# A change to a kernel

A Trainium2 kernel in raw Bass. Each change is traced through the code before it is run; then its result is given, and at the end why.

## The inputs

From the reference program:

~~~python
D_MODEL = 1024
BATCH = 1
SEQ = 256
DEPTH = 2
N_A_LAYERS = DEPTH // 2
N_B_LAYERS = DEPTH - N_A_LAYERS
CHUNK = 128
A_EXPAND = 2
A_WIDTH = A_EXPAND * D_MODEL
A_GROUPS = 16
A_GROUP_DIM = A_WIDTH // A_GROUPS
HEAD_DIM = 64
N_Q_HEADS = D_MODEL // HEAD_DIM
N_KV_HEADS = max(1, N_Q_HEADS // 8)
Q_PER_KV = N_Q_HEADS // N_KV_HEADS
B_WIDTH = N_Q_HEADS * HEAD_DIM
KV_WIDTH = N_KV_HEADS * HEAD_DIM
WINDOW = 128
ROPE_THETA = 10000.0
EPS = 1e-5
N_MIXERS = 2
N_RET_LAYERS = (DEPTH + 1) // 2
N_MLA_LAYERS = DEPTH // 2
DN_ALPHA = (2.0 * DEPTH) ** 0.25
DN_BETA = (8.0 * DEPTH) ** -0.25
LN_EPS = 1e-5
ROPE_BASE = 10000.0
RET_HEADS = 4
RET_DK = D_MODEL // RET_HEADS
RET_DV = 2 * RET_DK
RET_HK = RET_HEADS * RET_DK
RET_HV = RET_HEADS * RET_DV
RET_IN = 2 * RET_HK + 2 * RET_HV
RET_CHUNK = 128
MLA_HEADS = 8
MLA_NOPE = 128
MLA_ROPE = 64
MLA_VDIM = 128
MLA_Q_RANK = 384
MLA_KV_RANK = 256
MLA_IN = MLA_Q_RANK + MLA_KV_RANK + MLA_ROPE
MLA_QBLOCK = 128
PEER_HEADS = 8
def setup_inputs(seed=0):
    out = dict(first_inputs(seed))
    for name, value in second_inputs(seed + 1).items():
        if name != "x":
            out[name + "_2"] = value
    return out
def setup_inputs(seed=0):
    import zlib
    import numpy as np
    out = dict(_drawn_inputs(seed))
    spreads = {}
    factors = {'a_norm_g': 5.345,
     'a_ln_g': 8.0,
     'a_ln_b': 8.0,
     'a_bs': 8.0,
     'kv_norm_g': 8.0,
     'b_kv': 4.573,
     'b_norm_g': 8.0,
     'b_bq': 8.0,
     'b_sinks': 3.894,
     'ret_gn_g_2': 8.0,
     'ret_gn_b_2': 8.0,
     'mla_q_norm_2': 8.0,
     'mla_kv_norm_2': 8.0,
     'peer_u_2': 2.94}
    for name, (base, spread) in spreads.items():
        noise = np.random.default_rng([zlib.crc32(name.encode()), seed]).standard_normal(out[name].shape)
        drawn = base * np.exp(spread * noise) if base else spread * noise
        out[name] = __import__('jax').numpy.asarray(drawn.astype(out[name].dtype))
    for name, factor in factors.items():
        out[name] = (out[name] * factor).astype(out[name].dtype)
    return out
~~~

## The kernel

This version passes the check below. Parts that the changes do not touch are left out, as marked.

~~~python
from contextlib import ExitStack
import numpy as np
import concourse.bass as bass
from concourse import mybir
P = 128
T = 256
NB = T // P
D = 1024
DC = D // P
W_A = 2048
RING = 2
SPLIT = 4
# ... lines 13 to 52 left out
X_STAGES = [
# ... lines 54 to 71 left out
X0, _ = first_index(X_STAGES)
# ... lines 73 to 94 left out
def build(nc, h_kept, slabs, x_in, cols_in, rows_in, ws_in, keys_in, pos_row, pos_col, rope_in, diff_in, out):
# ... lines 96 to 99 left out
    with ctx:
# ... lines 101 to 103 left out
        def sem(name):
            if name not in made:
                made[name] = ctx.enter_context(nc.semaphore(name))
            return made[name]
# ... lines 108 to 113 left out
        ring = [sb(f"ring{i}", [P, 2048]) for i in range(RING)]
        w_hi = sb("w_hi", [P, SPLIT, 1024], f32r)
        w_lo = sb("w_lo", [P, SPLIT, 1024], f32r)
# ... lines 117 to 131 left out
        rstd = sb("rstd", [P, 8])
# ... lines 133 to 158 left out
        xs = area(0, NB, D)
# ... lines 160 to 251 left out
        def pair_taken(l, m):
            return sem(f"pair_taken{l}_{m % 2}"), m // 2
# ... lines 254 to 262 left out
        slab_loaded = [[sem(f"slab_loaded{i}_{half}") for half in range(2)] for i in range(RING)]
        hi_ready = sem("hi_ready")
        split_ready = sem("split_ready")
# ... lines 266 to 288 left out
        def x_read(eng, stage, i=None):
            tiles = range(max(0, XTILES[stage] - 4), XTILES[stage]) if i is None else [i]
# ... lines 291 to 308 left out
                    eng.wait_ge(g_free[s % 4], tiles_before(s) + 1)
        R_a = area(29440, 4, 320)
        probsT = {"b": [flat(B_pT0)[:, 512 * i:512 * (i + 1)] for i in range(4)]
                       + [flat(B_pT1)[:, 512 * i:512 * (i + 1)] for i in range(8)],
                  "m": [flat(M_pT)[:, 512 * i:512 * (i + 1)] for i in range(MLA_H)]}
        @block.sync
        def _(sp):
# ... lines 316 to 325 stand in the diff
                        sp.wait_ge(split_ready, it * (2 * RING) + (2 * (j - RING) + half + 1))
                        load(j, half, slabs[bass.ds(it * RING + j, 1)].rearrange("a p n -> (a p) n"))
            for s in range(N_SLABS // RING * RING, N_SLABS):
                for half in range(2):
                    sp.wait_ge(split_ready, 2 * (s - RING) + half + 1)
                    load(s % RING, half, slabs[s])
            for i in range(2 * NB):
                b, half = i // 2, slice(i % 2 * 512, (i % 2 + 1) * 512)
                sp.wait_ge(sem("h_ffn1"), i + 1)
                sp.dma_start(out[b * P:(b + 1) * P, half], h[:, b, half]).then_inc(sem("out_stored"), 16)
            sp.wait_ge(sem("out_stored"), 16 * 2 * NB)
        @block.tensor
        def _(pe):
# ... lines 339 to 346 left out
            def half_ready(s, r, half):
                pe.wait_ge(split_ready, r * 8 + (2 * s + half + 1))
# ... lines 349 to 358 left out
            def wide_half(stage, g, p, half, src, blocks, parts=range(2)):
                q = 2 * ((SLAB0[stage] + g * WIDE[stage] + p) % 2) + half
                for i in parts:
                    c = 4 * p + 2 * half + i
                    for b in blocks:
                        last = triple(G[wide_slab(stage, g, b) % 4][:, :],
                                      [x[:, c, b * P:(b + 1) * P] for x in src],
                                      [x[:, q, i * 512:(i + 1) * 512] for x in (w_hi, w_lo)],
                                      c == 0, c == 4 * WIDE[stage] - 1)
                return last
            def project_wide(stage, src, ready=None, first=0, needed=lambda p, half: 2 * p + half + 1, following=None):
                per, groups = WIDE[stage], SLABS[stage] // WIDE[stage]
                def inputs_ready(g, p, half):
                    half_ready(SLAB0[stage] + g * per + p, 0, half)
                    if ready is not None:
                        pe.wait_ge(ready, needed(p, half))
                for g in range(first, groups):
# ... lines 376 to 378 left out
                    for p in range(per - 2 if tail else per):
                        for half in range(2):
                            inputs_ready(g, p, half)
                            wide_half(stage, g, p, half, src, range(NB)).then_inc(half_done, 1)
                    if tail:
                        for p in (per - 2, per - 1):
                            for half in range(2):
                                inputs_ready(g, p, half)
                                last = wide_half(stage, g, p, half, src, [0])
                        last.then_inc(sem(f"front_{stage}"), 1)
                        for p, half in ((per - 2, 0), (per - 2, 1), (per - 1, 0)):
                            wide_half(stage, g, p, half, src, [1]).then_inc(half_done, 1)
# ... lines 391 to 397 stand in the diff
                    for n, (c, part) in enumerate(chunks[half]):
                        if c % 4 == 0:
                            pe.wait_ge(sem(rounded), 2 * b + c // 4 + 1)
                        nc.tensor.matmul(out, hi[:, c, :], w_hi[:, 2 * (s % 2) + half, part],
                                         start=first and half == 0 and n == 0, stop=False, skip_group_check=True)
                def rest_of_weights(half, stop=False):
                    q = half_ready(s, 0, half)
                    for c, part in chunks[half]:
                        nc.tensor.matmul(out, hi[:, c, :], w_lo[:, q, part], start=False,
                                         stop=stop and (c, part) == chunks[half][-1], skip_group_check=True)
                def rest_of_activations(half):
                    for c, part in chunks[half]:
                        if c % 4 == 0:
                            rest(2 * b + c // 4)
                        last = nc.tensor.matmul(out, lo[:, c, :], w_hi[:, 2 * (s % 2) + half, part], start=False,
                                                stop=final and c == DC - 1 and transposed is None, skip_group_check=True)
                    if b == 1:
                        last.then_inc(half_done, 1)
                if transposed is not None:
                    for half in range(2):
                        rounded_parts(half)
                    rest_of_weights(0)
                    for half in range(2):
                        rest_of_activations(half)
                    transposed(0)
                    rest_of_weights(1, final)
                    transposed(1)
# ... lines 425 to 434 stand in the diff
                    for half in range(2):
                        rounded_parts(half)
                        rest_of_weights(half)
                        rest_of_activations(half)
            def lead_wide(stage, src, transpose_second, rounded, rest, by_slab=False):
                for p, b in ((0, 0), (0, 1), (1, 0), (1, 1)) if by_slab else ((0, 0), (1, 0), (0, 1), (1, 1)):
                    if p == 0:
                        bank_free(wide_slab(stage, 0, b), 0)
                    chunks = [[(4 * p + 2 * half + i, slice(i * 512, (i + 1) * 512)) for i in range(2)] for half in range(2)]
# ... lines 444 to 450 stand in the diff
                bank = G[s % 4]
                for half in range(2):
                    if half and between is not None:
                        between()
                    q = half_ready(s, r, half)
                    kh = (k + 1) // 2
                    for i in range(kh if half == 0 else k - kh):
                        c = half * kh + i
                        for a in range(2):
                            act = [x[:, c, a * P:(a + 1) * P] if rows else x[:, c, :] for x in src]
                            w = [x[:, q, i * 256:(i + 1) * 256] if rows else x[:, q, i * 256 + a * P:i * 256 + (a + 1) * P]
                                 for x in (w_hi, w_lo)]
# ... lines 463 to 465 left out
            def lead_rows(stage, src, transpose_second, rounded, rest):
                for b in range(NB):
                    for s in (SLAB0[stage], SLAB0[stage] + 1):
                        if b == 0:
                            bank_free(s, 0)
                        chunks = [[(4 * half + i, slice(i * T, (i + 1) * T)) for i in range(4)] for half in range(2)]
                        lead_part(s, G[s % 4][:, b * T:(b + 1) * T], b, chunks, src, rounded, rest, b == 0, True,
                                  transposed=transpose_second if b == 0 and s > SLAB0[stage] else None)
            def project_merged(l, m):
# ... lines 475 to 481 left out
                for half in range(2):
                    q = half_ready(s, 0, half)
                    parts = [(4 * half + i, a, slice(i * 256 + a * P, i * 256 + (a + 1) * P)) for i in range(4) for a in range(2)]
                    for c, a, w in parts:
                        nc.tensor.matmul(GG[pair][:, a, :], w_hi[:, q, w], hT_both[:, c, :, :].rearrange("p s t -> p (s t)"),
                                         start=c == 0, stop=False, skip_group_check=True)
                    for c, a, w in parts:
                        last = nc.tensor.matmul(GG[pair][:, a, 0:T], w_lo[:, q, w], hT_hi[:, c, :], start=False,
                                                stop=c == DC - 1, skip_group_check=True)
                    last.then_inc(half_done, 1)
            def project(stage, src, k, rows, count=None):
                s0, n = SLAB0[stage], SLABS[stage] if count is None else count
                for j, r in rounds(n):
                    project_slab(s0 + j, r, src, k, rows)
            def project_rows(stage, src, k):
                project(stage, src, k, True)
            def project_cols(stage, src, k):
                project(stage, src, k, False)
# ... lines 500 to 504 left out
            def transpose_rows(stage, src, chunks=DC, tiles=None):
                for i in range(XTILES[stage]) if tiles is None else tiles:
                    tile = x_begin(stage, i)
                    for a in range(min(2, chunks - 2 * i)):
# ... lines 509 to 513 left out
            def transpose_block(stage, src, ready, b, halves=(0, 1)):
                for i in halves:
                    pe.wait_ge(sem(ready), 2 * b + i + 1)
                    tile = x_begin(stage, 2 * b + i)
                    for c in range(4):
                        o = (4 * i + c) * P
                        last = nc.tensor.transpose(tile[:, c * P:(c + 1) * P], src[:, b, o:o + P], ident[:, :])
                    last.then_inc(x_full, 1)
            def keep_busy(bank, n):
                for _ in range(n):
# ... lines 524 to 530 left out
            def release_used():
                for stage, i in used:
                    pe.wait_ge(x_full, X0[stage] + i + 1)
                    pe.sem_inc(half_done, 1)
                used.clear()
            def attention(name, scores, transposes, values, between=None):
                for kind, k in attention_order(name):
                    stage = f"{name}_{kind}{k}"
                    if kind == "t":
                        if between is not None:
                            between(k, 0)
# ... lines 542 to 559 left out
                    elif kind == "v":
                        last = values(k, tile)
                    else:
                        for to, src in transposes(k):
                            last = nc.tensor.transpose(tile[:, to:to + P], src, ident[:, :])
                    last.then_inc(x_full, 1)
                    if kind == "t":
                        release_used()
                        if between is not None:
                            between(k, 1)
            hT = (hT_hi, hT_lo)
            cT = (M_cTh, M_cTl)
            def busy_at_start(n):
# ... lines 573 to 581 stand in the diff
            project_cols("a_u", hT, DC)
            pe.wait_ge(sem("vn_ready"), 1)
            pe.wait_ge(sem("ws_masked"), 8)
            for i in range(8):
                if i == 4:
                    project_slab(SLAB0["a_g"], 0, hT, DC, False)
                tile = x_begin("a_sv", i)
# ... lines 589 to 594 left out
            for n in range(1, SLABS["a_g"]):
                project_slab(SLAB0["a_g"] + n, 0, hT, DC, False)
            project_wide("a_out", (A_yh, A_yl), sem("a_y_ready"),
                         following=lambda: transpose_block("b_tr", xs, "xs_b", 0))
            lead_wide("b_q", hT, lambda i: transpose_block("b_tr", xs, "xs_b", 1, [i]), "rounded_b_tr",
                      lambda i: pe.wait_ge(sem("b_rest"), i + 1))
            project_wide("b_q", hT, first=1)
            x_read(pe, "b_tr")
            project_rows("b_kv", (hKV_hi, hKV_lo), DC)
            project_slab(SLAB0["b_g"], 0, hT, DC, False)
            def gate_chunk(n):
# ... lines 606 to 610 left out
                for a in range(2):
                    last = triple(G[s % 4][:, a * T:(a + 1) * T],
                                  [x[:, q, (c % 4) * 256 + a * P:(c % 4) * 256 + (a + 1) * P] for x in (w_hi, w_lo)],
                                  [x[:, c, :] for x in hT], c == 0 and a == 0, c == DC - 1)
# ... lines 615 to 698 left out
            def experts(l):
# ... lines 700 to 799 left out
                pe.sem_inc(half_done, 1)
# ... lines 801 to 816 left out
            def keys_values(n, tile):
                q = 2 * (SLAB0[f"m_kv{n // 4}"] % 2) + n // 2 % 2
                for a in range(2):
                    part = tile[:, a * T:(a + 1) * T]
                    for c in range(2):
                        w0 = (2 * (n % 2) + c) * T
                        first, final = (a, c) == (0, 0), c == 1
# ... lines 824 to 852 left out
            for j in range(SLABS["m_q"]):
                for half in range(2):
# ... lines 855 to 862 left out
                    for c in range(3):
                        for a in range(2):
                            o = tile[:, a * T:(a + 1) * T]
                            if j == 0:
                                last = triple(o, [x[:, 2 + c, a * P:(a + 1) * P] for x in cT],
                                              [x[:, q, c * T:(c + 1) * T] for x in (w_hi, w_lo)],
                                              c == 0 and a == 0, c == 2)
                            else:
                                last = triple(o, [x[:, q, c * T + a * P:c * T + (a + 1) * P] for x in (w_hi, w_lo)],
# ... lines 872 to 919 left out
            experts(1)
        @block.scalar
        def _(act):
            def row(dst, name, loaded="rows_loaded", a=0, n=None):
                n = ROWN[name] if n is None else n
                src = rows_in[0:1, ROW0[name] + a:ROW0[name] + a + n]
                act.dma_start(dst, src.broadcast_to([P, n])).then_inc(sem(loaded), 16)
# ... lines 927 to 934 stand in the diff
            row(R_invf, "invf_row", "pos_loaded")
            def split_half(s, half, r=0):
                j = s % 2
                act.wait_ge(slab_loaded[j][half], r * 32 + 16 * (s // 2 + 1))
                n = 2 * s + half - SPLIT
                if n >= 0:
                    act.wait_ge(half_done, r * 8 + (n + 1))
                n = columns_of(s)
                nc.scalar.activation(w_hi[:, 2 * j + half, 0:n], ring[j][:, half * 1024:half * 1024 + n],
                                     ACT.Copy).then_inc(hi_ready, 1)
            def split(s, r=0):
                for half in range(2):
                    split_half(s, half, r)
            def slabs_of(stage, first=0, count=None):
                count = SLABS[stage] if count is None else count
                s0 = SLAB0[stage] + first
                if count % 4 or count < 8:
                    for j in range(count):
                        yield j, first + j
                        if s0 + j + RING < N_SLABS:
                            split(s0 + j + RING)
                else:
                    with act.Fori(0, count // 4) as it:
                        for j in range(4):
                            yield j, it * 4 + (first + j)
                            split(s0 + j + RING, it)
            def only_split(stage, first=0, count=None):
                for _ in slabs_of(stage, first, count):
                    pass
            def root(name, n):
                act.wait_ge(sem(f"var_{name}"), 1)
                nc.scalar.activation(rstd[:, 0:n], rstd[:, 0:n], ACT.Sqrt).then_inc(sem(f"std_{name}"), 1)
            def root_block(name, b):
                act.wait_ge(sem(f"var_{name}"), b + 1)
                nc.scalar.activation(rstd[:, b:b + 1], rstd[:, b:b + 1], ACT.Sqrt).then_inc(sem(f"std_{name}"), 1)
# ... lines 970 to 972 left out
            def round_tile(stage, to, n, g=None, done=None, after=None):
                b, i = n // 2, n % 2
                tile, _ = x_tile(act, stage, n)
                if after is not None:
                    act.wait_ge(sem(after), n + 1)
                if g is None:
                    last = nc.scalar.activation(to[:, 4 * i:4 * i + 4, b * P:(b + 1) * P],
                                                tile[:, :].rearrange("p (c t) -> p c t", c=4), ACT.Copy)
                else:
                    for c in range(4):
                        last = nc.scalar.activation(to[:, 4 * i + c, b * P:(b + 1) * P], tile[:, c * P:(c + 1) * P],
                                                    ACT.Copy, scale=col(g, 4 * i + c))
# ... lines 985 to 1004 left out
            def round_T(stage, to, scale=None, tiles=4):
                for i in range(tiles):
                    tile, _ = x_tile(act, stage, i)
                    for dst, g in zip(to, scale or [None]):
# ... lines 1009 to 1011 left out
                        for a in range(min(2, dst.shape[1] - 2 * i)):
                            last = nc.scalar.activation(dst[:, 2 * i + a, :], tile[:, a * T:(a + 1) * T], ACT.Copy,
                                                        scale=col(g, 2 * i + a))
                    last.then_inc(sem(f"rounded_{stage}"), 1)
            def take_T(stage, dst, tiles=(0, 2)):
                for i in tiles:
                    tile, free = x_tile(act, stage, i)
                    nc.scalar.activation(flat(dst[:, 2 * i:2 * i + 2, :]), tile[:, :], ACT.Copy).then_inc(free, 1)
            def take_cols(stage, dst, func=ACT.Copy, every=1, first=0, count=None):
# ... lines 1021 to 1024 left out
            def take_wide(stage, dst, blocks, then={}, done=None):
                def take(g, b):
                    tile, free = w_tile(act, stage, g, b)
                    nc.scalar.activation(dst[:, b, g * 512:(g + 1) * 512], tile[:, :], ACT.Copy
                                         ).then_inc(sem(done) if done else free, 1)
                for j in range(SLABS[stage]):
                    if j % 2:
                        take(j // 2, 0)
                    elif j and 1 in blocks:
                        take(j // 2 - 1, 1)
                    if SLAB0[stage] + j + RING < N_SLABS:
                        split(SLAB0[stage] + j + RING)
# ... lines 1037 to 1040 left out
            def take_rows(stage, dst, every=1):
                for j, n in slabs_of(stage):
                    if j % every == 0:
                        tile, free = g_tile(act, stage, j, n)
                        nc.scalar.activation(dst[:, :, at(n, 256)], tile[:, :].rearrange("p (b n) -> p b n", b=NB),
                                             ACT.Copy).then_inc(free, 1)
            def attention(name, sinks, scale, round_to=None, then={}):
                for kind, k in attention_order(name):
                    stage = f"{name}_{kind}{k}"
                    if kind == "s":
# ... lines 1051 to 1056 left out
                        for u in range(n):
                            keys = s.shape[2]
                            last = nc.scalar.activation(s[:, u, :], tile[:, u * keys:(u + 1) * keys], ACT.Exp,
                                                        bias=negm[:, row + u:row + u + 1], scale=scale,
                                                        accum_out=rsum[:, row + u:row + u + 1])
                        last.then_inc(free, 1)
                    elif kind == "t":
                        tile, free = x_tile(act, stage, 0)
                        nc.scalar.activation(probsT[name][k], tile[:, :], ACT.Copy).then_inc(free, 1)
                    elif kind == "v" and round_to is not None:
                        tile, _ = x_tile(act, stage, 0)
                        nc.scalar.activation(flat(round_to[:, 2 * k:2 * k + 2, :]), tile[:, :], ACT.Copy
                                             ).then_inc(sem(f"rounded_{name}"), 1)
                    if (kind, k) in then:
                        then[kind, k]()
            root_block("a", 0)
# ... lines 1073 to 1087 stand in the diff
                act.wait_ge(sem("angles"), 1)
                nc.scalar.activation(sinT, R_a[:, 2, 0:T], ACT.Sin)
                nc.scalar.activation(cosT, R_a[:, 3, 0:T], ACT.Sin)
                nc.scalar.activation(rope_row[:, :, 1, :], R_a[:, 2, T:].rearrange("p (b f) -> p b f", b=NB), ACT.Sin)
                nc.scalar.activation(rope_row[:, :, 0, :], R_a[:, 3, T:].rearrange("p (b f) -> p b f", b=NB),
                                     ACT.Sin).then_inc(sem("rotary_ready"), 1)
            def decay_logs():
# ... lines 1095 to 1117 left out
            for i in range(8):
                s = SLAB0["a_g"] + i
                act.wait_ge(half_done, 2 * (s + 1))
                nc.scalar.activation(G[s % 4][:, :], G[s % 4][:, :], ACT.Silu).then_inc(sem("a_silu"), 1)
                if i < 7:
                    split(s + RING)
                act.wait_ge(sem("a_times"), i + 1)
                nc.scalar.activation(flat(A_yh[:, 2 * i:2 * i + 2, :]), G[s % 4][:, :], ACT.Copy
                                     ).then_inc(sem("a_rounded"), 1)
            split(SLAB0["a_g"] + 7 + RING)
            def keep_residual(b, g):
                s = wide_slab("a_out", g, b)
                act.wait_ge(sem("xs_b"), 2 * b + g + 1)
                nc.scalar.activation(h[:, b, g * 512:(g + 1) * 512], G[s % 4][:, :], ACT.Copy).then_inc(g_free[s % 4], 1)
# ... lines 1132 to 1139 left out
            split_half(SLAB0["b_q"] + RING, 0)
            round_tile("b_tr", hKV_hi, 0, "kv_g", "rounded_kv", "b_rest")
            split_half(SLAB0["b_q"] + RING, 1)
            round_tile("b_tr", hKV_hi, 1, "kv_g", "rounded_kv", "b_rest")
            split_half(SLAB0["b_q"] + 1 + RING, 0)
# ... lines 1145 to 1153 left out
            nc.scalar.activation(flat(B_kTo)[64:128, :], tile[64:128, :], ACT.Copy).then_inc(free, 1)
# ... lines 1155 to 1183 left out
            for i in range(8):
                tile, free = x_tile(act, "r_y", i)
                nc.scalar.activation(R_y[:, i % 2, (i // 2) * RET_DV:(i // 2 + 1) * RET_DV], tile[:, :],
                                     ACT.Copy).then_inc(free, 1)
# ... lines 1188 to 1197 left out
            def experts(l):
# ... lines 1199 to 1204 left out
                def take_query_columns():
                    for i in range(2):
                        tile, free = x_tile(act, f"p_qt{l}", i)
                        nc.scalar.activation(flat(K_q[:, 2 * i:2 * i + 2, :]), tile[:, :], ACT.Copy).then_inc(free, 1)
# ... lines 1209 to 1214 left out
                def copy_part(m):
# ... lines 1216 to 1218 left out
                    nc.scalar.activation(addend[:, :, :], parts_of(m)[1], ACT.Copy).then_inc(sem(f"part_copied{l}"), 1)
                for n in range(8):
# ... lines 1221 to 1226 left out
                    elif n < 2:
# ... lines 1228 to 1231 left out
                        act.sem_inc(free, 1)
                    else:
                        nc.scalar.activation(flat(K_q)[:, at(n, 512)], tile[:, :], ACT.Copy).then_inc(free, 1)
# ... lines 1235 to 1269 left out
                def hot1(x):
# ... lines 1271 to 1279 left out
                    nc.scalar.activation(hot[:, x % 3, :, :], hot[:, x % 3, :, :], ACT.Relu, bias=1.0,
                                         scale=-1.0).then_inc(sem(f"hot1_{l}"), 1)
# ... lines 1282 to 1300 left out
                for n in range(GATED + SPAN, 64):
                    if n == 63:
                        act.wait_ge(half_done, 2 * SLAB0[f"v{l}"] - 1)
                        x_read(act, f"p_w{l}")
                        for j in range(4):
                            nc.scalar.activation(hT_hi[:, j, :], big[:, at(j, T)], ACT.Copy).then_inc(sem(f"gated_hi{l}"), 1)
# ... lines 1307 to 1322 left out
            def round_latents(stage, i, chunks):
                tile, _ = x_tile(act, stage, i)
# ... lines 1325 to 1327 left out
            def latent_norm(name, r, a, z):
                act.wait_ge(sem(f"var_{name}"), 1)
                nc.scalar.activation(rstd[:, r:r + NB], rstd[:, r:r + NB], ACT.Sqrt).then_inc(sem(f"std_{name}"), 1)
# ... lines 1331 to 1334 left out
            def take_keys_values(stage, i, n):
                tile, free = x_tile(act, stage, i)
                if n % 2 == 0:
                    nc.scalar.activation(flat(M_kn[:, n:n + 2, :]), tile[:, :], ACT.Copy).then_inc(free, 1)
                else:
                    nc.scalar.activation(M_v[:, :, (n - 1) * P:(n + 1) * P], tile[:, :].rearrange("p (b n) -> p b n", b=NB),
                                         ACT.Copy).then_inc(free, 1)
# ... lines 1342 to 1344 left out
            for n in range(3):
                tile, free = g_tile(act, "m_in", n, n)
                nc.scalar.activation(M_c[:, :, at(n, 256)], tile[:, :].rearrange("p (b n) -> p b n", b=NB),
                                     ACT.Copy).then_inc(free, 1)
# ... lines 1349 to 1367 left out
            nc.scalar.activation(M_krTo[64:128, :], tile[64:128, 0:T], ACT.Copy).then_inc(free, 1)
            for i in range(4):
                tile, free = x_tile(act, "m_qo" if i == 3 else "m_qn", i % 3)
                nc.scalar.activation(flat(M_qn)[:, 512 * i:512 * (i + 1)], tile[:, :], ACT.Copy).then_inc(free, 1)
# ... lines 1372 to 1384 left out
        def _(dve):
# ... lines 1386 to 1391 left out
            def stats(name, rows, centered, gathered=None, middle=None):
# ... lines 1393 to 1407 left out
                if centered:
                    V.tensor_scalar(rstd[:, 0:n], mv[:, 0:n, 1], EPS, None, ALU.add).then_inc(sem(f"var_{name}"), 1)
# ... lines 1410 to 1430 left out
            def norm_block(name, tiles, w, b, between=None):
# ... lines 1432 to 1439 left out
                for g, (tile, free) in enumerate(tiles):
# ... lines 1441 to 1443 left out
                    dve.sem_inc(free, 1)
# ... lines 1445 to 1447 left out
            def rest_tile(stage, hi, lo, n, g=None, rounded=None, done=None):
                b, i = n // 2, n % 2
                tile, free = x_tile(dve, stage, n)
                dve.wait_ge(sem(rounded or f"rounded_{stage}"), n + 1)
                if g is None:
                    last = V.tensor_tensor(lo[:, 4 * i:4 * i + 4, b * P:(b + 1) * P],
                                           tile[:, :].rearrange("p (c t) -> p c t", c=4),
                                           hi[:, 4 * i:4 * i + 4, b * P:(b + 1) * P], ALU.subtract)
                else:
                    for c in range(4):
                        last = V.scalar_tensor_tensor(lo[:, 4 * i + c, b * P:(b + 1) * P], tile[:, c * P:(c + 1) * P],
                                                      col(g, 4 * i + c), hi[:, 4 * i + c, b * P:(b + 1) * P],
                                                      ALU.mult, ALU.subtract)
                last.then_inc(sem(done) if done else free, 1)
# ... lines 1462 to 1474 left out
            def split(hi, lo, x):
                link(V.tensor_copy(hi, x))
                return V.tensor_tensor(lo, x, hi, ALU.subtract)
# ... lines 1478 to 1481 left out
            def rotate(x, n, table, tmp, done):
# ... lines 1483 to 1491 left out
                V.tensor_tensor(x1, t[0], t[1], ALU.subtract)
                V.tensor_tensor(x2, t[2], t[3], ALU.add).then_inc(done, 1)
            def rotate_bank(x, n, table, tmp, outs, done):
# ... lines 1495 to 1503 left out
                for y in outs:
                    V.tensor_tensor(y[:, :, :, 0:32], x1, t[0], ALU.subtract)
                    last = V.tensor_tensor(y[:, :, :, 32:64], x2, t[1], ALU.add)
                last.then_inc(done, 1)
            def rest_half(s, half):
                dve.wait_ge(hi_ready, 2 * s + half + 1)
                V.tensor_tensor(w_lo[:, 2 * (s % 2) + half, :], ring[s % 2][:, half * 1024:(half + 1) * 1024],
                                w_hi[:, 2 * (s % 2) + half, :], ALU.subtract).then_inc(split_ready, 1)
            def attention(name, sinks, scale, prepare, take_values, taken_at, then={}, taken_ahead={}):
                def maximum(k):
# ... lines 1514 to 1516 left out
                    if sinks:
                        head = row % 16
                        sink = B_sink[:, head:head + s.shape[1]]
                        link(V.scalar_tensor_tensor(mx[:, m], mx[:, m], scale, sink, ALU.mult, ALU.max))
                        V.tensor_tensor(esink[:, m], sink, mx[:, m], ALU.subtract)
                    V.tensor_scalar(negm[:, m], mx[:, m], -1.0 if sinks else -scale, None, ALU.mult
# ... lines 1523 to 1535 left out
                for k in range(UNITS[name]):
                    normalize(k)
                    for i in taken_ahead[k] if k in taken_ahead else []:
                        take_values(i)
                    if k + 2 < UNITS[name]:
                        maximum(k + 2)
                    if k in then:
                        then[k]()
                    for i in taken_at[k] if k in taken_at else []:
# ... lines 1545 to 1552 stand in the diff
                if b == 1:
# ... lines 1554 to 1565 stand in the diff
                V.tensor_copy(R_a[:, 1, 0:T], pos_i[:, :])
                link(V.tensor_copy(mx[:, 0:NB], posc_i[:, :]))
                V.tensor_scalar(R_a[:, 0, 0:T], R_a[:, 1, 0:T], col("invf", 0), None, ALU.mult)
                for b in range(NB):
                    last = V.tensor_scalar(R_a[:, 0, T + 32 * b:T + 32 * b + 32], R_invf, mx[:, b:b + 1], None, ALU.mult)
                link(last)
                link(V.tensor_scalar(R_a[:, 1, :], R_a[:, 0, :], 1.0 / (2 * np.pi), 12582912.0, ALU.mult, ALU.add))
                link(V.tensor_scalar(R_a[:, 1, :], R_a[:, 1, :], 12582912.0, None, ALU.subtract))
            def angles_within_pi():
                src = 0
                for part in (6.28125, 0.0019350051879882812, 3.019916050561733e-07):
                    link(V.scalar_tensor_tensor(R_a[:, 2, :], R_a[:, 1, :], -part, R_a[:, src, :], ALU.mult, ALU.add))
                    src = 2
# ... lines 1579 to 1607 left out
            for b in range(NB):
                parts = [slice(q * 1024, (q + 1) * 1024) for q in range(2)]
                banks = [XX[q][:, :, :].rearrange("p a n -> p (a n)") for q in range(2)]
                for part, bank in zip(parts, banks):
                    last = V.tensor_scalar(bank, A_v[:, b, part], mv[:, b, 0:1], rstd[:, b:b + 1], ALU.subtract, ALU.mult)
# ... lines 1613 to 1629 left out
            for i in range(8):
# ... lines 1631 to 1638 left out
                dve.sem_inc(g_free[s % 4], 1)
# ... lines 1640 to 1646 left out
            def normed(tiles, b):
                for g, (tile, _) in enumerate(tiles):
                    V.tensor_scalar(half_row(xs, b, g), tile, rstd[:, b:b + 1], None, ALU.mult).then_inc(sem("xs_b"), 1)
# ... lines 1650 to 1664 left out
            for i in range(4):
# ... lines 1666 to 1672 left out
                dve.sem_inc(free, 1)
# ... lines 1674 to 1682 left out
            dve.sem_inc(free, 1)
            take_T("b_qtr", B_qT)
            def b_unit(k):
                n = units["b"][k][0].shape[1]
                tile, _ = x_tile(dve, f"b_s{k}", 0)
# ... lines 1688 to 1698 left out
            dve.wait_ge(split_ready, 2 * (SLAB0["b_g"] + 3))
# ... lines 1700 to 1703 left out
            def final_norm(tiles, b):
                inverse_root("fin", b)
                for g, (tile, free) in enumerate(tiles):
# ... lines 1707 to 1709 left out
                    dve.sem_inc(free, 1)
# ... lines 1711 to 1720 left out
            def r_v_rest(i):
# ... lines 1722 to 1725 left out
                V.tensor_tensor(R_vl[:, b, part], tile[:, :], R_vh[:, b, part], ALU.subtract).then_inc(free, 1)
# ... lines 1727 to 1734 left out
            for i in range(8):
# ... lines 1736 to 1741 left out
                dve.sem_inc(free, 1)
            dve.sem_inc(sem("r_qk_ready"), 8)
            def r_s_rest(i):
                tile, free = x_tile(dve, "r_s", i)
                dve.wait_ge(sem("rounded_r_s"), i + 1)
                V.tensor_tensor(flat(R_sl[:, i, :, :]), tile[:, :], flat(R_sh[:, i, :, :]), ALU.subtract).then_inc(free, 1)
# ... lines 1748 to 1760 left out
            V.tensor_scalar(rstd[:, 0:8], mv[:, 0:8, 1], EPS, None, ALU.add).then_inc(sem("var_gn"), 1)
# ... lines 1762 to 1766 left out
            def r_rest(i):
# ... lines 1768 to 1772 left out
                dve.sem_inc(x_free[x % 4], 1)
# ... lines 1774 to 1807 left out
            def experts(l):
                rest_block(f"p_tr{l}", *hT, 1)
                V.memset(big[:, GATED * 512:22528], 1.0).then_inc(sem(f"ungated{l}"), 1)
                def sum_parts(m):
# ... lines 1812 to 1815 left out
                    if m < QUERIES:
                        dve.wait_ge(sem(f"summed{l}"), m + 1)
                        dve.sem_inc(pair_taken(l, m)[0], 1)
# ... lines 1819 to 1886 left out
                for b in range(NB):
# ... lines 1888 to 1891 left out
                    V.scalar_tensor_tensor(lo, gate, GATE_UNIT, hi, ALU.mult, ALU.subtract).then_inc(free, 1)
# ... lines 1893 to 1959 left out
                def gated(j, key):
# ... lines 1961 to 1963 left out
                    V.tensor_tensor(hT_lo[:, j, :], x, hT_hi[:, j, :], ALU.subtract).then_inc(sem(f"gated_split{l}"), 1)
                def rest_of_weights(j, it):
                    slot = (s0 + j // 2) % RING
                    dve.wait_ge(hi_ready, it * 4 + (2 * s0 + j + 1))
                    V.tensor_tensor(w_lo[:, 2 * slot + j % 2, :], ring[slot][:, (j % 2) * 1024:(j % 2 + 1) * 1024],
                                    w_hi[:, 2 * slot + j % 2, :], ALU.subtract).then_inc(split_ready, 1)
                dve.wait_ge(split_ready, 2 * (s0 + RING))
# ... lines 1971 to 1991 left out
            def latent_variance(name, r, a, z, slabs):
# ... lines 1993 to 2008 left out
                V.reciprocal(rstd[:, r:r + NB], rstd[:, r:r + NB]).then_inc(sem(f"inverse_{name}"), 1)
# ... lines 2010 to 2027 left out
            for i in range(2):
# ... lines 2029 to 2032 left out
                dve.sem_inc(free, 1)
            take_T("m_qrt", M_qrT, (0,))
            def m_rest(i):
# ... lines 2036 to 2038 left out
                V.tensor_tensor(flat(M_oTl[:, two, :]), tile[:, :], flat(M_oTh[:, two, :]), ALU.subtract).then_inc(free, 1)
            def m_unit(k):
                tile, _ = x_tile(dve, f"m_s{k}", 0)
# ... lines 2042 to 2045 left out
            for b in range(NB):
                norm_block("mix1", [first[b], add_part("m_out", ALPHA, 1, b)], lnw, b,
                           (lambda: rest_block("p_tr1", *hT, 0)) if b else None)
            experts(1)
        @block.gpsimd
        def _(pool):
# ... lines 2052 to 2056 left out
            Q = nc.gpsimd
            link(Q.memset(ident[:, :], 0.0))
            Q.affine_select(out=ident[:, :], in_=ident[:, :], compare_op=ALU.not_equal, fill=1.0, base=0,
                            pattern=[[-1, P]], channel_multiplier=1).then_inc(sem("ident_ready"), 1)
            link(Q.iota(iota_i[:, :], pattern=[[1, P]], base=0, channel_multiplier=0))
            Q.tensor_copy(iota[:, :], iota_i[:, :]).then_inc(sem("ident_ready"), 1)
            def split(first, last):
                def one(s, r):
                    j, n = s % 2, columns_of(s)
                    for half in range(2):
                        pool.wait_ge(hi_ready, r * 8 + (2 * s + half + 1))
                        Q.tensor_tensor(w_lo[:, 2 * j + half, 0:n], ring[j][:, half * 1024:half * 1024 + n],
                                        w_hi[:, 2 * j + half, 0:n], ALU.subtract).then_inc(split_ready, 1)
                n = (last - first) // 4
                if n > 1:
                    with pool.Fori(0, n) as it:
                        for j in range(4):
                            one(first + j, it)
# ... lines 2075 to 2081 stand in the diff
                two = A_ws[:, 2 * q:2 * q + 2, :]
                Q.affine_select(out=two, in_=two, compare_op=ALU.is_ge, fill=0.0, base=0,
                                pattern=[[0, 2], [1, P]], channel_multiplier=-1).then_inc(sem("ws_masked"), 1)
            link(Q.memset(B_mask, 0.0))
            link(Q.affine_select(out=B_mask, in_=B_mask, compare_op=ALU.is_ge, fill=NEG, base=-1,
                                 pattern=[[1, T]], channel_multiplier=-1))
            link(Q.affine_select(out=B_mask, in_=B_mask, compare_op=ALU.is_ge, fill=NEG, base=P,
                                 pattern=[[-1, T]], channel_multiplier=1))
            Q.tensor_copy(ident_r[:, :], ident[:, :])
            Q.tensor_copy(B_mask_r, B_mask).then_inc(sem("b_mask_ready"), 1)
            pool.wait_ge(sem("b_mask_ready"), 1)
            split(16, SLAB0["b_q"] + RING)
            pool.wait_ge(half_done, 2 * SLAB0["b_q"])
            pool.wait_ge(split_ready, 2 * (SLAB0["b_q"] + RING))
            for i, (a, part) in enumerate(((B_kTe, slice(64, P)), (B_kTo, slice(0, 64)), (B_vz, slice(0, P)))):
                Q.memset(flat(a)[part, :], 0.0).then_inc(sem("pads_zero"), 1)
                pool.wait_ge(sem("pads_zero"), i + 1)
            split(SLAB0["b_q"] + RING, SLAB0["b_g"] + 3)
            pool.wait_ge(split_ready, 2 * (SLAB0["b_out"] + RING))
            split(SLAB0["b_out"] + RING, SLAB0["v0"] + RING)
            pool.wait_ge(split_ready, 2 * SLAB0["m_in"])
            split(SLAB0["m_in"], SLAB0["m_in"] + RING)
            pool.wait_ge(half_done, 2 * SLAB0["m_in"])
            pool.wait_ge(split_ready, 2 * (SLAB0["m_in"] + RING))
            for i, (a, part) in enumerate(((M_krTe, slice(64, P)), (M_krTo, slice(0, 64)))):
                Q.memset(a[part, :], 0.0).then_inc(sem("pads_zero"), 1)
                pool.wait_ge(sem("pads_zero"), i + 4)
            split(SLAB0["m_in"] + RING, SLAB0["m_q"] + SLABS["m_q"])
            split(SLAB0["m_q"] + SLABS["m_q"], SLAB0["v1"] + RING)
def kernel(**inputs):
# ... lines 2112 to 2115 left out
    def halves(s):
        n, _, k, width = s.shape
# ... lines 2118 to 2122 left out
    def slabs_of(w):
        k, n = w.shape
        chunks = min(DC, k // P)
        s = w.reshape(k // (P * chunks), chunks, P, n // 256, 256).transpose(3, 0, 2, 1, 4)
        return halves(s.reshape(-1, P, chunks, 256))
# ... lines 2128 to 2161 left out
    slabs = np.empty((N_SLABS, P, 2048), f32)
# ... lines 2163 to 2213 left out
~~~

## The check

Each version is built for the chip and then run in the instruction-level simulator with its race detector on. The run must end, and the outputs must be finite and agree with the reference within bounds. A version can fail by a data race, a semaphore race, a deadlock, NaN or inf, wrong values, a read of memory that it has not written, or a refusal by the build. The simulator fills memory that was never written with NaN and refuses most reads of bytes that still belong to an earlier tile.

## Change 1, to the kernel above

~~~diff
--- before.py
+++ after.py
@@ -316,10 +316,12 @@
             def load(slot, half, slab):
                 cols1024 = slice(half * 1024, (half + 1) * 1024)
                 sp.dma_start(ring[slot][:, cols1024], slab[:, cols1024]).then_inc(slab_loaded[slot][half], 16)
-            sp.dma_start(h[:, 0, :], x_in[0:P, :]).then_inc(sem("x_loaded0"), 16)
-            for s in range(RING):
-                for half in range(2):
-                    load(s, half, slabs[s])
+            sp.dma_start(h[:, 0, 0:512], x_in[0:P, 0:512]).then_inc(sem("x_loaded0_0"), 16)
+            load(0, 0, slabs[0])
+            sp.dma_start(h[:, 1, 0:512], x_in[P:T, 0:512]).then_inc(sem("x_loaded1_0"), 16)
+            load(0, 1, slabs[0])
+            for half in range(2):
+                load(1, half, slabs[1])
             with sp.Fori(1, N_SLABS // RING) as it:
                 for j in range(RING):
                     for half in range(2):
@@ -391,7 +393,7 @@
                         wide_half(stage, g, per - 1, 1, src, [1], [0])
                         following()
                         wide_half(stage, g, per - 1, 1, src, [1], [1]).then_inc(half_done, 1)
-            def lead_part(s, out, b, chunks, src, rounded, rest, first, final, between=None, transposed=None):
+            def lead_part(s, out, b, chunks, src, rounded, rest, first, final, between=None, transposed=None, by_kind=False):
                 hi, lo = [x[:, :, b * P:(b + 1) * P] for x in src]
                 def rounded_parts(half):
                     pe.wait_ge(hi_ready, 2 * s + half + 1)
@@ -425,10 +427,19 @@
                 elif b == 0:
                     for half in range(2):
                         rounded_parts(half)
+                    rest_of_weights(0)
+                    if between is None:
+                        rest_of_weights(1)
+                    for half in range(2):
+                        rest_of_activations(half)
+                    if between is not None:
+                        between()
+                        rest_of_weights(1)
+                elif by_kind:
+                    for half in range(2):
+                        rounded_parts(half)
                     for half in range(2):
                         rest_of_weights(half)
-                        if half == 0 and between is not None:
-                            between()
                     for half in range(2):
                         rest_of_activations(half)
                 else:
@@ -444,7 +455,8 @@
                     lead_part(SLAB0[stage] + p, G[wide_slab(stage, 0, b) % 4][:, :], b, chunks, src, rounded, rest,
                               p == 0, p == 1, (lambda: [transpose_second(i) for i in range(2)])
                               if by_slab and (p, b) == (0, 0) else None,
-                              ((lambda i: None) if by_slab else transpose_second) if (p, b) == (1, 0) else None)
+                              ((lambda i: None) if by_slab else transpose_second) if (p, b) == (1, 0) else None,
+                              by_slab and (p, b) == (0, 1))
             def project_slab(s, r, src, k, rows, between=None):
                 hi, lo = src
                 bank_free(s, r)
@@ -573,9 +585,9 @@
                 for _ in range(n):
                     nc.tensor.matmul(X[(X0["a_tr"] + 2) % 4][:, 0:P], ident[:, :], ident[:, :], start=True, stop=True)
             pe.wait_ge(sem("ident_ready"), 2)
-            busy_at_start(22)
+            busy_at_start(15)
             transpose_block("a_tr", xs, "xs_a", 0)
-            busy_at_start(4)
+            busy_at_start(2)
             lead_wide("a_v", hT, lambda i: transpose_block("a_tr", xs, "xs_a", 1, [i]), "rounded_a_tr",
                       lambda i: x_read(pe, "a_tr", i), True)
             project_wide("a_v", hT, first=1)
@@ -927,8 +939,9 @@
             def norm_weights(name, to):
                 row(to[:, 0, :], name, "lnw_loaded", 0, D)
                 row(to[:, 1, :], name, "lnw_loaded", D, D)
-            act.dma_start(h[:, 1, :], x_in[P:T, :]).then_inc(sem("x_loaded1"), 16)
+            act.dma_start(h[:, 0, 512:D], x_in[0:P, 512:D]).then_inc(sem("x_loaded0_1"), 16)
             act.dma_start(cols[:, :], cols_in).then_inc(sem("cols_loaded"), 16)
+            act.dma_start(h[:, 1, 512:D], x_in[P:T, 512:D]).then_inc(sem("x_loaded1_1"), 16)
             act.dma_start(pos_i, pos_row.broadcast_to([P, T])).then_inc(sem("pos_loaded"), 16)
             act.dma_start(posc_i, pos_col).then_inc(sem("pos_loaded"), 16)
             row(R_decay, "decay", "pos_loaded")
@@ -1073,15 +1086,11 @@
             split_half(0, 0)
             act.wait_ge(sem("cols_loaded"), 16)
             round_tile("a_tr", hT_hi, 0, "a_g")
+            split_half(0, 1)
             root_block("a", 1)
-            split_half(0, 1)
-            act.wait_ge(sem("a_scale"), 1)
-            for g in range(2):
-                nc.scalar.activation(xs[:, 1, g * 512:(g + 1) * 512], h[:, 1, g * 512:(g + 1) * 512], ACT.Copy,
-                                     scale=rstd[:, 1:2]).then_inc(sem("xs_a"), 1)
             round_tile("a_tr", hT_hi, 1, "a_g")
+            split_half(1, 0)
             round_tile("a_tr", hT_hi, 2, "a_g")
-            split_half(1, 0)
             round_tile("a_tr", hT_hi, 3, "a_g")
             split_half(1, 1)
             def rotary_tables():
@@ -1545,8 +1554,8 @@
                         take_values(i)
             hT = (hT_hi, hT_lo)
             for b in range(NB):
-                dve.wait_ge(sem(f"x_loaded{b}"), 16)
                 for g in range(2):
+                    dve.wait_ge(sem(f"x_loaded{b}_{g}"), 16)
                     last = V.bn_stats(st[:, 2 * b + g, :], h[:, b, g * 512:(g + 1) * 512])
                 link(last)
                 variance("a", b, False)
@@ -1554,12 +1563,12 @@
                     dve.wait_ge(sem("cols_loaded"), 16)
                     rest_tile("a_tr", *hT, 0, "a_g")
                 inverse_root("a", b)
-                if b == 1:
-                    dve.sem_inc(sem("a_scale"), 1)
-                    rest_tile("a_tr", *hT, 1, "a_g")
-                for g in range(2 if b == 0 else 0):
+                for g in range(2):
                     V.tensor_scalar(half_row(xs, b, g), half_row(h, b, g), rstd[:, b:b + 1], None,
                                     ALU.mult).then_inc(sem("xs_a"), 1)
+            dve.wait_ge(split_ready, 1)
+            rest_half(0, 1)
+            rest_tile("a_tr", *hT, 1, "a_g")
             rest_block("a_tr", *hT, 1, "a_g")
             def turns_of_angles():
                 dve.wait_ge(sem("pos_loaded"), 16 * 4)
@@ -2075,7 +2084,10 @@
                     first += 4 * n
                 for s in range(first, last):
                     one(s, 0)
-            split(0, 8)
+            pool.wait_ge(hi_ready, 1)
+            Q.tensor_tensor(w_lo[:, 0, :], ring[0][:, 0:1024], w_hi[:, 0, :], ALU.subtract).then_inc(split_ready, 1)
+            pool.wait_ge(split_ready, 2)
+            split(1, 8)
             pool.wait_ge(sem("ws_loaded"), 16)
             for q in range(8):
                 split(8 + q, 9 + q)
~~~

### Trace

1. Hunks in order.
 - SP: `x_in` is loaded into `h` in half rows under `x_loaded0_0` and `x_loaded1_0`, interleaved with slabs 0 and 1.
 - `lead_part` gains `by_kind`. Its `b == 0` branch is reordered: weights 0, activations, `between()`, weights 1.
 - `lead_wide` sets `by_kind` for (p, b) = (0, 1) when `by_slab`.
 - `busy_at_start` counts go from 22 to 15 and from 4 to 2 (an X bank).
 - ACT DMAs: right half rows under `x_loaded0_1` and `x_loaded1_1`.
 - ACT stream: `split_half(0, 1)` precedes `root_block("a", 1)`, the `a_scale` wait and the `xs` row 1 writes go, and `split_half(1, 0)` moves ahead of tile 2.
 - DVE: waits per half row, writes `xs` for both blocks, then does `rest_half(0, 1)`.
 - Pool: slab 0 half 0 by hand, a wait on `split_ready` 2, then `split(1, 8)`.

2. Loads. Four DMAs cover `h[:, b, 0:512]` and `h[:, b, 512:D]` for b = 0, 1, each with its own semaphore raised by 16. DVE runs `dve.wait_ge(sem(f"x_loaded{b}_{g}"), 16)` directly before the `bn_stats` of the same 512 columns. The names match for all four (b, g). The later `half_row(h, b, g)` reads are on DVE after both waits. ACT's old read of `h[:, 1]` is deleted along with its `a_scale` wait and increment. Slices of `x_in` are 128 by 512 on both sides. No byte is read unloaded in the printed lines.

3. Slab loads. Slab 0 half 0, slab 0 half 1, then both halves of slab 1 still go to `ring[0]` and `ring[1]`, each on its own `slab_loaded` semaphore. First refill: it = 1, j = 0, half 0 waits `split_ready` >= 4 - 4 + 1 = 1; half 1 waits >= 2. The increment of 2 is now DVE's; does it still cover the readers of `ring[0][:, 1024:2048]`? `rest_half(0, 1)` waits `hi_ready` >= 2, so ACT's read is complete, and its own completion gives the increment. Both readers are covered.

4. Could `split_ready` be met by the wrong increment, now that two engines raise its first counts? Pool raises it to 1 after `hi_ready` 1. DVE holds at `dve.wait_ge(split_ready, 1)`, then raises it to 2. Pool holds at `pool.wait_ge(split_ready, 2)` before `split(1, 8)`, whose first increment is 3. The increments form a chain, so every value has one possible source. PE's `half_ready(0, 0, 0)` waits 1 and `half_ready(0, 0, 1)` waits 2, which are w_lo[0] by Pool and w_lo[1] by DVE.

5. `split(1, 8)`: n = 7 // 4 = 1, so the loop branch `if n > 1` is skipped and `first += 4 * n`, indented inside it, is skipped too. Then s = 1..7 runs as `one(s, 0)`: s = 1 waits `hi_ready` 3 and 4, s = 4 waits 9 and 10, s = 7 waits 15 and 16. The old form gave the same targets: s = 4 was r = 1, slab 0, 8 + 1 = 9. After slab 7 `split_ready` stands at 16, so `split(8 + q, 9 + q)` continues in count.

6. Is w_lo[1] overwritten too early? Its next writer is Pool for slab 2 half 1, after `hi_ready` 6. ACT's `split_half(2, 1)` has n = 4 + 1 - 4 = 1 and waits `half_done` >= 2. That increment comes from `rest_of_activations(1)` at (0, 1). In the `by_kind` order all `rest_of_weights` matmuls are issued before it, and those of (0, 0) earlier still. The Trainium skill's TensorE page says matmuls start and complete in program order, so increment 2 covers all reads of w_lo[1] and w_hi[1]. Increment 1 likewise covers half 0, as `rest_of_activations(0)` is the last user of w_hi[0].

7. Operands of `rest_half(0, 1)`: w_lo[:, 1, :], ring[0][:, 1024:2048], w_hi[:, 1, :], all SBUF at partition 0, 1024 columns. The wide a_v projection uses two 512-column parts per half, so 1024 columns are meaningful. `rest_half` is defined in the DVE function above this call. Pool's hand-written instruction uses the same shapes with half 0 and touches no PSUM.

8. PE walk of (0, 0). `rounded_parts(0)` waits `hi_ready` 1 and `rounded_a_tr` 1; `rounded_parts(1)` waits `hi_ready` 2. Weights 0 wait `split_ready` 1. Activations half 0 call rest(0), the DVE residue of tile 0. Then `between()` transposes block 1 after `xs_a` 3 and 4, and weights 1 wait `split_ready` 2. Does rest(0) ahead of `between()` close a cycle? DVE does `rest_tile` 0 inside b = 1 before `inverse_root("a", 1)`; it needs only tile 0 and ACT's `round_tile` 0, neither of which needs block 1.

9. ACT walk: root 0, half (0, 0), tile 0, half (0, 1), root 1, tile 1, half (1, 0), tile 2, tile 3, half (1, 1). Root 1 needs `var_a` 2, raised by DVE before `rest_tile` 0. DVE's `inverse_root` 1 then needs root 1, which lies behind `split_half(0, 1)`; that one needs only a DMA (n = -3, no `half_done` wait). Slab 1's halves also have negative n. DVE then needs `split_ready` 1 (Pool, after `hi_ready` 1), `hi_ready` 2, and `rounded_a_tr` 2 from tile 1. Tile 2 needs block 1 transposed, which PE reaches by step 8. No cycle appears.

10. PE at (0, 1), by kind: c = 0 waits `rounded_a_tr` 3 (tile 2), and rest(2) waits DVE's `rest_block`, after its `rest_tile` 1. At (1, 0): c = 4 waits `rounded_a_tr` 2, and half 1 waits `hi_ready` 4, ACT's last item after tile 3. Its weights wait `split_ready` 3 and 4, given by Pool after the hold on 2. All are reachable.

11. Accumulation. The `start` flag stays on the first c = 0 matmul of each of the two G banks and later ones accumulate, so reordering only changes rounding. Transposes in `between()` write X banks, whose bits are separate. Callers without `between` keep weights 0, weights 1, activations, the old sequence; `lead_rows` and `b_q` do not set `by_kind`.

12. `xs` block 1 on DVE. `xs_a` 1..4 are now all DVE increments, in order, and `transpose_block` waits 2b + i + 1 = 3 and 4. Is the scalar `rstd[:, 1:2]` fresh? The vector page warns that a same-engine read after write is stale without a wait. The body of `inverse_root` is left out. Block 0 already uses `rstd[:, 0:1]` on DVE right after the same call in the passing kernel, and the old `dve.sem_inc(sem("a_scale"), 1)` published `rstd[:, 1:2]` to ACT straight after it, which required the write to be complete. That supports a wait inside the helper.

13. Fewer `busy_at_start` matmuls write X tile 2's bank before its transpose, on the same queue; nothing counts them. The semaphore total rises by one (four loads for two, less `a_scale`); the total cannot be formed here.

14. The riskiest new access is DVE's write of w_lo[1] within Pool's sequence. It is closed by `dve.wait_ge(split_ready, 1)` and `pool.wait_ge(split_ready, 2)`. No fault was found, and the order across engines has no cycle; the forecast is a pass.

Verdict before the run: it passes the check (chance of passing: 90 in 100).

### Result

The version passed the check. It also gave the right result on a Trainium2 chip.

## Why change 1 passed

A near version failed with a semaphore race:

~~~text
SemaphoreRace: DVE (I-15265) increments semaphore 105:split_ready from 1 to 2 and is not ordered after SP (I-19698)'s wait for it >= 1, which can be met by Pool (I-19386) (incremented it to 1) and also by this update: on hardware the wait may pass after either.
~~~

From that version to this one:

~~~diff
--- before.py
+++ after.py
@@ -1567,4 +1567,5 @@
                     V.tensor_scalar(half_row(xs, b, g), half_row(h, b, g), rstd[:, b:b + 1], None,
                                     ALU.mult).then_inc(sem("xs_a"), 1)
+            dve.wait_ge(split_ready, 1)
             rest_half(0, 1)
             rest_tile("a_tr", *hT, 1, "a_g")
~~~

The weakest place is `split_ready`, which two engines now raise at the start: Pool for slab 0 half 0 and DVE, through `rest_half(0, 1)`, for half 1. Waits read the count as an order: PE's `half_ready(0, 0, 0)` and SP's first refill of `ring[0][:, 0:1024]` both wait for 1 and take it to mean that Pool has finished half 0.

`rest_half(0, 1)` itself waits only for `hi_ready` >= 2, which ACT can reach before Pool has finished. The added `dve.wait_ge(split_ready, 1)` lets DVE increment only after Pool's, so 1 has one source. Pool's `pool.wait_ge(split_ready, 2)` before `split(1, 8)` keeps 2 DVE's alone.

The near version lacks just the DVE wait. Its message says that SP's wait for >= 1 can be met by Pool and also by DVE's update. The rule, from the message, is that a wait must not be open to different unordered increments. On a chip (not run for that version) SP could then overwrite the ring half while Pool reads it, or PE could read `w_lo[:, 0, :]` before Pool has written it. In the passing kernel before the change Pool alone raised the first counts, through `split(0, 8)`.

The trace in hindsight. Step 4 decided it: it asked which increment can meet each wait and closed the question with the DVE wait for 1 and the Pool wait for 2. The near version's message confirms the first of these; no run shows the kernel without the Pool wait. Recounted: the refill target 4 - 4 + 1 = 1, slab 4's `hi_ready` targets 9 and 10, n = 1 for slab 2 half 1 and the net gain of one semaphore all hold.

Step 12 rested on the left-out body of `inverse_root`, supported by the old `a_scale` increment. The pass leaves the simulator no complaint there, and the chip gave the right result. It also settles step 13's uncounted semaphore total as far as the build goes.

To carry over. When part of a counted chain of increments moves to a second engine, check that each engine's increment is ordered after the other's preceding increments, or after every wait that those increments meet, so that a wait on a count stands for one particular piece of work.
